# A change to a kernel

A Trainium2 kernel in raw Bass. Each change is traced through the code before it is run; then its result is given, and at the end why.

## The inputs

From the reference program:

~~~python
D_MODEL = 1024
BATCH = 1
SEQ = 256
DEPTH = 2
DEC_BATCH = 1
DEC_SEQ = 64
PAST_LEN = 512
CHUNK = 64
EPS = 1e-6
NEG_INF = -1e30
POOL_WINDOWS = (2, 4, 8, 16)
POOL_GROUPS = 4
POOL_GROUP_DIM = D_MODEL // 8
POOL_WIDTH = POOL_GROUPS * POOL_GROUP_DIM
POOL_HIST = 16 - 1
SWA_HEADS = 8
SWA_KV_HEADS = 2
SWA_HEAD_DIM = 64
SWA_GROUP = SWA_HEADS // SWA_KV_HEADS
SWA_WIDTH = SWA_HEADS * SWA_HEAD_DIM
SWA_KV_WIDTH = SWA_KV_HEADS * SWA_HEAD_DIM
WINDOW = 128
WINDOW_CHUNKS = WINDOW // CHUNK
BAND = WINDOW + CHUNK
NUM_BUCKETS = 32
MAX_DISTANCE = 128
MLA_HEADS = 8
MLA_NOPE_DIM = 64
MLA_ROPE_DIM = 32
MLA_QK_DIM = MLA_NOPE_DIM + MLA_ROPE_DIM
MLA_V_DIM = 64
MLA_Q_LORA = 384
MLA_KV_LORA = 256
MLA_WIDTH = MLA_HEADS * MLA_V_DIM
ROPE_THETA = 10000.0
Q_BLOCK = 128
N_BRANCH = 3
D_FF = -(-8 * D_MODEL // (3 * 256)) * 256
OFF_SWA_Q = POOL_WIDTH
OFF_SWA_K = OFF_SWA_Q + SWA_WIDTH
OFF_SWA_V = OFF_SWA_K + SWA_KV_WIDTH
OFF_MLA_Q = OFF_SWA_V + SWA_KV_WIDTH
~~~

The reference program's inputs, by name, type and shape:

~~~text
x_prompt: float32 [1, 256, 1024]
x_sample: float32 [1, 64, 1024]
cache_mla_latent: float32 [2, 1, 512, 256]
cache_mla_krope: float32 [2, 1, 512, 32]
cache_swa_k: float32 [2, 1, 128, 2, 64]
cache_swa_v: float32 [2, 1, 128, 2, 64]
state_pool: float32 [2, 1, 15, 512]
rel_bias: float32 [32, 8]
norm_mix: float32 [2, 1024]
w_in: float32 [2, 1024, 5024]
pool_w: float32 [2, 4, 128, 128]
pool_scale: float32 [2, 512]
swa_q_norm: float32 [2, 64]
swa_k_norm: float32 [2, 64]
swa_sink: float32 [2, 8]
mla_q_norm: float32 [2, 384]
mla_w_qup: float32 [2, 384, 768]
mla_kv_norm: float32 [2, 256]
mla_w_kvup: float32 [2, 256, 1024]
mla_qk_q_norm: float32 [2, 96]
mla_qk_k_norm: float32 [2, 96]
w_branch_pool: float32 [2, 512, 1024]
w_branch_swa: float32 [2, 512, 1024]
w_branch_mla: float32 [2, 512, 1024]
w_out: float32 [2, 1024, 1024]
norm_ffn: float32 [2, 1024]
w_gate_up: float32 [2, 1024, 5632]
w_down: float32 [2, 2816, 1024]
~~~

## The kernel

This version passes the check below. Parts that the changes do not touch are left out, as marked.

~~~python
import math
from contextlib import ExitStack
import concourse.bass as bass
import numpy as np
from concourse import mybir
F32 = mybir.dt.float32
F32R = mybir.dt.float32r
ALU = mybir.AluOpType
ACT = mybir.ActivationFunctionType
AX = mybir.AxisListType
ds = bass.ds
DEPTH, D, SEQ, DEC, PAST = 2, 1024, 256, 64, 512
T = SEQ + DEC
KC = D // 128
DFF = 2816
FC = DFF // 128
EPS = 1e-6
CHUNK, WINDOW, BAND = 64, 128, 192
MH, QK, NOPE, ROPE = 8, 96, 64, 32
NKEY = SEQ + DEC + PAST
KP = NKEY // 2
SK = (DEC + PAST) // 2
KB = -(-NKEY // 128)
POOLS = (2, 4, 8, 16)
HIST = 15
FULLW = HIST + SEQ + HIST + DEC
MSCALE = 1.0 / math.sqrt(QK)
U_KV, U_KR, U_QL, U_KVK, U_KVV, U_POOL, U_SK, U_SV, U_SQ, U_PW, U_QUP, U_GATE, U_MERGE, U_OUT, U_FFN, U_DOWN = (
    0, 2, 3, 6, 7, 8, 12, 13, 14, 18, 19, 22, 46, 58, 66, 110)
NU = 132
RING = 4
LEAD = 3
EARLY = 6
WARM = 5
T_KV, T_KR, T_QL, T_POOL, T_SK, T_SV, T_SQ, T_TV, T_PY, T_Q, T_ATT, T_MERGE, T_FFN = (
    0, 2, 3, 6, 10, 11, 12, 16, 18, 22, 30, 71, 87)
NT = 131
ITEMS, SW_ITEMS = 9, 5
BR_GATES = 12
def gate_unit(g):
    return U_GATE + (g if g < BR_GATES else BR_GATES + 3 * (g - BR_GATES))
def branch_unit(b, r):
    return U_GATE + BR_GATES + 3 * r + 1 + b
def gate_tile(g):
    if g < BR_GATES:
        return T_ATT + g + (0 if g < 2 else (g - 2) // 2)
    return T_ATT + BR_GATES + SW_ITEMS + 6 * (g - BR_GATES)
def branch_tile(b, m):
    return T_ATT + BR_GATES + SW_ITEMS + 6 * (m // 2) + 1 + 2 * b + m % 2
def item_tile(i):
    return T_ATT + (4 + 3 * i if i < SW_ITEMS else BR_GATES + SW_ITEMS + 6 * (i - SW_ITEMS) + 5)
N_KV, N_Q, N_SWK, NNORM = 0, 1, 2, 3
NSTAT = NNORM + 2
C_MIX, C_FFN, C_PS, C_SWQ, C_SWK, C_MQ, C_MKV, C_GQ, C_GK, C_SINK, NPAR = 0, 8, 16, 20, 21, 22, 25, 27, 28, 29, 33
K_ONES, K_BLK, K_ID, K_TAB, K_COR, K_EPS, K_ROW, K_NEG, NCST = 0, 128, 256, 384, 704, 768, 770, 898, 962
VBLK = [(0, 128), (64, 128), (256, 128), (128, 64), (192, 64), (384, 64)]
SWA = [(0, 64, 0, None), (0, 128, 0, None), (0, 192, 0, 3), (64, 192, 1, 4), (256, 192, 2, 5)]
class Signals:
    def __init__(self, sem):
        self.x_in = [sem(f"x_in{i}") for i in range(3)]
        self.warm_zero = sem("warm_zero")
        self.par_in = sem("par_in")
        self.cst_in = sem("cst_in")
# ... lines 64 to 81 left out
        self.tile_full = sem("tile_full")
        self.tile_free = sem("tile_free")
# ... lines 84 to 135 left out
        self.pt_copied_act = sem("pt_copied_act")
        self.yp_high = sem("yp_high")
        self.ya_high = sem("ya_high")
# ... lines 139 to 157 left out
def trunk(nc, w_all, x_in, par_in, cst_in, rb_in, oh_in, lat_in, kr_in, swk_in, swv_in, hist_in,
          y_out, lat_out, kr_out, k_out, v_out, pool_out, scratch):
    base = [(nc.sbuf_base + 63) // 64 * 64]
    def at(name, shape, dt, offset):
        return nc.alloc_sbuf_tensor_at(name, shape, dt, offset=offset)
    def size(shape):
        return int(np.prod(shape[1:])) * 4
    def sb(name, shape, dt=F32):
        t = at(name, shape, dt, base[0])
        base[0] += (size(shape) + 31) // 32 * 32
        return t
    X = sb("X", [128, KC, T])
    AH = sb("AH", [128, KC, T], F32R)
    AL = sb("AL", [128, KC, T], F32R)
    raw = sb("raw", [128, RING, 1024])
    WH = sb("WH", [128, RING, 1024], F32R)
    WL = sb("WL", [128, RING, 1024], F32R)
# ... lines 175 to 187 left out
    SQ = at("SQ", [128, 4, T], F32, r0)
# ... lines 189 to 191 left out
    Kt = sb("Kt", [98, MH, NKEY])
    V = sb("V", [128, 7, 512])
    rQ = base[0]
    Q = sb("Q", [98, MH, T])
    rz = base[0]
    qw = sb("qw", [128, 2, 5, 128])
    P2 = sb("P2", [64, 512])
    base[0] = rz + 10240
    Kn = at("Kn", [128, 2, MH, QK], F32, rz)
    sqn = at("sqn", [128, 2, 512], F32, rz + 2 * MH * QK * 4)
    Vs = sb("Vs", [128, 6, 128])
    kT = sb("kT", [128, 448])
    qsr = at("qsr", [128, 4, T], F32, rQ)
    kvr = at("kvr", [128, 2, T], F32, rQ)
    qlr = at("qlr", [128, 3, T], F32, rQ + 4 * T * 4)
    Pm = at("Pm", [128, 1408], F32, rz)
    PTm = at("PTm", [128, 1408], F32, rz + 1408 * 4)
    BH = at("BH", [128, KC, T], F32R, r1)
    BL = at("BL", [128, KC, T], F32R, r1 + KC * T * 4)
# ... lines 211 to 216 left out
    G = sb("G", [128, 16, T])
    yAH = sb("yAH", [128, 8, T], F32R)
    yAL = sb("yAL", [128, 8, T], F32R)
    Ps = sb("Ps", [128, 4, BAND])
    PTs = sb("PTs", [128, 512])
# ... lines 222 to 240 left out
    vT = at("vT", [128, 448], F32, o)
# ... lines 242 to 259 left out
    psum = nc.alloc_psum_tensor("psum", [128, 8, 512], F32)
    s = Signals(nc.alloc_semaphore)
    raw_ready = [nc.alloc_semaphore(f"raw_ready{i}") for i in range(RING)]
    DVE_STEPS, POOL_STEPS = 40, 10
    def tbank(t):
        return 4 + t % 4
    def kbank(kb):
        return 4 + 2 * (kb % 2)
    def key0(kb):
        return min(kb * 128, NKEY - 128)
    def col(c, l, rows=slice(0, 128), n=1):
        return par[rows, ds(l * NPAR + c, n)]
    ones = cst[:, K_ONES:K_ONES + 128]
    blk = cst[:, K_BLK:K_BLK + 128]
    ident = cst[:, K_ID:K_ID + 128]
# ... lines 275 to 278 left out
    MASKED = QK + 2
    NEG = -1e30
# ... lines 281 to 303 left out
            t = T_POOL + u - U_POOL
        elif u >= U_KVK:
            return (s.v_full if u == U_KVV else s.kn_full), l * KB + KB
        else:
            t = u
        return s.tile_full, l * NT + t + 1
    ctx = ExitStack()
    block = ctx.enter_context(nc.Block())
    @block.sync
    def _(sp):
        sp.dma_start(raw[:, 0, :], w_all[0]).then_inc(raw_ready[0], 16)
        sp.dma_start(par[:, 0:DEPTH * NPAR], par_in).then_inc(s.par_in, 16)
        sp.dma_start(rb[:], rb_in).then_inc(s.rb_in, 16)
# ... lines 317 to 321 left out
        for i in range(1, EARLY):
            for q in range(RING):
# ... lines 324 to 328 left out
                if n < 8:
                    if n == 0:
                        sp.wait_ge(s.brel_copied, 1)
                    sp.dma_start(scratch.rearrange("h (q r) -> h q r", r=257)[n:n + 1, :, 0:255],
                                 brel[n:n + 1, None, 0:255].to_broadcast([1, 64, 255])).then_inc(s.brel_out, 16)
                    continue
                n -= 8
# ... lines 336 to 338 left out
                src = scratch[n, 63:63 + 64 * 256].rearrange("(q r) -> q r", q=64)[:, 0:BAND]
                sp.dma_start(bias[t % 2 * 64:t % 2 * 64 + 64, 2 * kv + t // 2, :], src).then_inc(s.bias_in, 16)
        with sp.Fori(EARLY, DEPTH * NU // RING) as i:
            for q in range(RING):
# ... lines 343 to 356 left out
    def _(pe):
        mm = nc.tensor.matmul
        def products(out, slot, c0, cols, high, low, first, last):
            mm(out, WH[:, slot, c0:c0 + cols], high, start=first, stop=False)
            mm(out, WH[:, slot, c0:c0 + cols], low, start=False, stop=False)
            return mm(out, WL[:, slot, c0:c0 + cols], high, start=False, stop=last)
        def open_tile(l, t):
            if T_POOL <= t < T_POOL + 4:
                pe.wait_ge(s.v_ready if t % 2 else s.kn_ready, l * KB + KB - (1 if t < T_POOL + 2 else 0))
            elif t >= 4:
                pe.wait_ge(s.tile_free, l * NT + t - 3)
        def dense(l, u, t):
            open_tile(l, t)
            pe.wait_ge(s.split_ready, l * NU + u + 1)
            out = psum[:, tbank(t), 0:T]
            for k in range(KC):
                last = products(out, u % RING, k * 128, 128, AH[:, k, :], AL[:, k, :], k == 0, k == KC - 1)
            last.then_inc(s.tile_full, 1)
# ... lines 375 to 391 left out
        def stat_bank(l, idx):
            if idx >= 4:
                pe.wait_ge(s.std_ready, l * NSTAT + idx - 3)
            return idx % 4
        def stat_one(l, n, sem, value, mat, rows, sq, width):
            b = stat_bank(l, n + 1)
            pe.wait_ge(sem, value)
            mm(psum[0:rows, b, 0:width], mat, sq, start=True, stop=True).then_inc(s.stat_full, 1)
        def stat_mix(l, which):
            b = stat_bank(l, 0 if which == 0 else NSTAT - 1)
            pe.wait_ge(s.cst_in, 16)
            pe.wait_ge(s.brel_copied, 1)
            pe.wait_ge(s.sq_used, 16 * l + 8 * which + 8)
            mm(psum[:, b, 0:T], ones, ssum[:], start=True, stop=True).then_inc(s.stat_full, 1)
        def turn_rope(l):
            for kb in range(KB):
                last = nc.tensor.transpose(psum[:, 3, kb * ROPE:(kb + 1) * ROPE],
                                           krT[64:96, key0(kb):key0(kb) + 128], ident[64:96, 64:96])
            last.then_inc(s.kr_turned, 1)
# ... lines 411 to 452 left out
        def scores(l, i):
# ... lines 454 to 457 left out
                pe.wait_ge(s.stat_applied, l * NNORM + N_SWK + 1)
                pe.wait_ge(s.cache_k, 16 * l + 16)
            if i == SW_ITEMS:
                pe.wait_ge(s.tile_free, l * NT + T_Q + MH)
                pe.wait_ge(s.mask_rows, 7 * l + 7)
            if i < 5:
                k0, nk, _, _ = SWA[i]
                for tp in range(2):
                    for kv in range(2):
                        rows = slice(kv * 64, kv * 64 + 64)
                        last = mm(psum[:, kv, tp * BAND:tp * BAND + nk],
                                  qw[rows, tp, i, :],
                                  kT[rows, k0:k0 + nk], start=True, stop=True)
                last.then_inc(s.s_full, 1)
                return
            for j in range(2):
                for hq in range(2):
                    h = 2 * (i - 5) + hq
                    mm(psum[hq * 64:hq * 64 + 64, 2 + j, 0:SK], Q[0:QK, h, SEQ:T],
                       Kt[0:QK, h, SEQ + j * SK:SEQ + (j + 1) * SK], start=True, stop=True)
            for hq in range(2):
                h = 2 * (i - 5) + hq
                for b, c0, nk in ((0, 0, 128), (1, 128, 256)):
                    last = mm(psum[:, hq, c0:c0 + nk], Q[0:MASKED, h, b * 128:b * 128 + 128], Kt[0:MASKED, h, 0:nk],
                              start=True, stop=True)
            last.then_inc(s.s_full, 1)
        def turn(l, i):
            if i == 0:
                pe.wait_ge(s.mq_root, l + 1)
            pe.wait_ge(s.p_norm, l * ITEMS + i + 1)
            tr = nc.tensor.transpose
            if i < 5:
                second = SWA[i][3]
                for t in range(4):
                    last = tr(psum[:, 2, t * 128:t * 128 + 128], Ps[:, t, 0:128], ident)
                if second is not None:
                    for t in range(4):
                        last = tr(psum[0:64, 3, t * 128:t * 128 + 128], Ps[:, t, 128:192], ident)
            else:
                for hq in range(2):
                    for b in range(3):
                        tr(psum[:, hq, b * 128:b * 128 + 128], Pm[:, hq * 384 + b * 128:hq * 384 + b * 128 + 128], ident)
                for kk in range(4):
                    tr(psum[:, 2, kk * 128:kk * 128 + 128], Pm[:, 768 + kk * 128:896 + kk * 128], ident)
                last = tr(psum[:, 3, 0:128], Pm[:, 1280:1408], ident)
            last.then_inc(s.pt_full, 1)
        def values(l, i):
            t = item_tile(i)
            open_tile(l, t)
            pe.wait_ge(s.pt_copied, l * ITEMS + i + 1)
            b = tbank(t)
            if i == 0:
                pe.wait_ge(s.tile_free, l * NT + T_TV + 2)
            if i < 5:
                _, _, first, second = SWA[i]
                out = [psum[kv * 64:kv * 64 + 64, b, 0:256].rearrange("p (t q) -> p t q", t=4) for kv in range(2)]
                if second is not None:
                    pe.wait_ge(s.pt_copied_act, 7 * l + i - 1)
                for kv in range(2):
                    p1 = PTs[:, kv * 256:kv * 256 + 256].rearrange("k (t q) -> k t q", t=4)
                    last = mm(out[kv], Vs[:, first, kv * 64:kv * 64 + 64], p1, start=True, stop=second is None)
                if second is not None:
                    for kv in range(2):
                        p2 = P2[:, kv * 256:kv * 256 + 256].rearrange("k (t q) -> k t q", t=4)
                        last = mm(out[kv], Vs[0:64, second, kv * 64:kv * 64 + 64], p2, start=False, stop=True)
            else:
                pe.wait_ge(s.pt_copied_act, 7 * l + i - 1)
                if i == SW_ITEMS:
                    pe.wait_ge(s.pad_rows, l + 1)
                rows = [slice(0, 64), slice(64, 128)]
                cols = [slice((2 * (i - 5) + hq) * 64, (2 * (i - 5) + hq) * 64 + 64) for hq in range(2)]
# ... lines 529 to 540 left out
        def gate(l, g):
            dense(l, gate_unit(g), gate_tile(g))
        def branch(l, u, t, yh, yl, k0):
            pe.wait_ge(s.split_ready, l * NU + u + 1)
            for m2 in range(2):
                open_tile(l, t + m2)
                for k in range(4):
                    last = products(psum[:, tbank(t + m2), 0:T], u % RING, (4 * m2 + k) * 128, 128,
                                    yh[:, k0 + k, :], yl[:, k0 + k, :], k == 0, k == 3)
                last.then_inc(s.tile_full, 1)
        def ffn_pair(l, j, q0):
            for q in (q0, q0 + 1):
                t = T_FFN + q
                pe.wait_ge(s.tile_free, l * NT + j * 4 + (t - 3))
                pe.wait_ge(s.split_ready, l * NU + j * 4 + (U_FFN + q + 1))
                slot = (U_FFN + q) % RING
                for k in range(KC):
                    last = products(psum[:, tbank(t), 0:T], slot, k * 128, 128, AH[:, k, :], AL[:, k, :],
                                    k == 0, k == KC - 1)
                last.then_inc(s.tile_full, 1)
        pe.wait_ge(s.warm_zero, 1)
        for _ in range(WARM):
            mm(psum[:, tbank(3), 0:T], ssum[:, 0:128], ssum[:], start=True, stop=True)
        pe.wait_ge(s.rb_in, 32)
        mm(psum[0:8, 0, 0:256], rb[:], onehot[:], start=True, stop=True).then_inc(s.brel_mm, 1)
        for l in range(DEPTH):
            two_dense(l, U_KV, (tbank(T_KV), tbank(T_KV + 1)), AH, AL, s.h_ready, 16 * l, s.tile_full,
# ... lines 568 to 598 left out
                    last.then_inc(s.stat_full, 1)
            pe.wait_ge(s.tile_free, l * NT + T_SV + 1)
            pe.wait_ge(s.cache_v, 16 * l + 16)
            for half in range(2):
                t = T_TV + half
                open_tile(l, t)
                for e in range(4 * half, 4 * half + 4 - 2 * half):
                    c0, n = VBLK[e]
                    n = min(128, 448 - c0)
                    last = nc.tensor.transpose(psum[0:n, tbank(t), (e % 4) * 128:(e % 4) * 128 + 128],
                                               vT[:, c0:c0 + n], ident)
                last.then_inc(s.tile_full, 1)
            pe.wait_ge(s.std_ready, l * NSTAT + NSTAT - 1)
            for tp in range(2):
                pe.wait_ge(s.sq_swq, 4 * l + 2 * tp + 2)
                for i in range(SW_ITEMS):
                    c = 32 + 4 * i + tp
# ... lines 616 to 704 left out
    def _(act):
        A = nc.scalar.activation
        def high(l, u):
            act.wait_ge(raw_ready[u % RING], (l * (NU // RING) + u // RING + 1) * 16)
            if u >= RING:
                act.wait_ge(*used(l, u - RING))
            nc.scalar.copy(WH[:, u % RING, :], raw[:, u % RING, :]).then_inc(s.high_ready, 1)
        def norm_chunk(l, which, k, high=True, square=True):
            if high:
                act.wait_ge(s.x_ready, 16 * l + 8 * which + k + 1)
                A(AH[:, k, :], X[:, k, :], ACT.Copy, scale=col((C_MIX, C_FFN)[which] + k, l)).then_inc(s.h_high, 1)
            if square:
                if k >= 4:
                    act.wait_ge(s.sq_used, 16 * l + 8 * which + k - 3)
                A(SQ[:, k % 4, :], X[:, k, :], ACT.Square).then_inc(s.sq_ready, 1)
        def window_query(l, t):
            act.wait_ge(s.tile_free, l * NT + T_SQ + t + 1)
            A(sqw[:, t // 2, :, t % 2 * 64:t % 2 * 64 + 64], qsr[:, t, :].rearrange("p (c q) -> p c q", c=5), ACT.Square) \
                .then_inc(s.sq_swq, 1)
            A(qw[:, t // 2, :, t % 2 * 64:t % 2 * 64 + 64], qsr[:, t, :].rearrange("p (c q) -> p c q", c=5), ACT.Copy,
              scale=col(C_SWQ, l)).then_inc(s.qz_ready, 1)
        def root(l, n, rows, width, count, e=eps):
            idx = n + 1
            act.wait_ge(s.stat_full, l * NSTAT + idx + 1)
            if n == 0:
                act.wait_ge(s.rstd_ready, 2 * l + 1)
            if n >= 2:
                act.wait_ge(s.stat_applied, l * NNORM + n - 1)
            A(stdk[0:rows, n % 2, 0:width], psum[0:rows, idx % 4, 0:width], ACT.Sqrt, scale=1.0 / count,
              bias=e[0:rows]).then_inc(s.std_ready, 1)
        def rope_rows(l):
            act.wait_ge(s.kr_turned, l + 1)
            src = psum[:, 3, 0:KB * ROPE].rearrange("p (b d) -> p b d", b=KB)
            nc.scalar.copy(krn[:], src).then_inc(s.kr_rows, 1)
            A(krs[:], src, ACT.Square).then_inc(s.kr_square, 1)
        def key_square(l, kb):
            act.wait_ge(s.kn_full, l * KB + kb + 1)
            if kb >= 2:
                act.wait_ge(s.k_ssq, l * KB + kb - 1)
            A(sqn[:, kb % 2, :], psum[:, kbank(kb), :], ACT.Square).then_inc(s.k_square, 1)
        def value_copy(l, kb):
            n = 128 if kb < KB - 1 else 64
            act.wait_ge(s.v_full, l * KB + kb + 1)
            nc.scalar.copy(V[0:n, kb, :], psum[128 - n:128, kbank(kb) + 1, :]).then_inc(s.v_ready, 1)
        def key_root(l, kb):
            if kb == 0:
                act.wait_ge(s.kr_mean, l + 1)
            act.wait_ge(s.k_ssq, l * KB + kb + 1)
            A(rk[:, kb, :], ssq[:, kb, :], ACT.Sqrt, scale=1.0 / QK, bias=krm[:, 1, kb:kb + 1]).then_inc(s.k_std, 1)
        def key_columns(l, kb):
            c = 0 if kb < KB - 1 else 64
            if kb == 0:
                act.wait_ge(s.gains, l + 1)
            act.wait_ge(s.kt_full, 2 * (l * KB + kb) + 1)
            A(Kt[0:QK, 0:4, key0(kb) + c:key0(kb) + 128],
              psum[0:QK, 0, :].rearrange("p (h n) -> p h n", h=4)[:, :, c:128], ACT.Copy,
              scale=kgain[0:QK]).then_inc(s.kt_act, 1)
        def query_sine(l, h):
            act.wait_ge(s.q_turned, 8 * l + h + 1)
            nc.scalar.copy(Q[64:96, h, :], psum[96:128, tbank(T_Q + h), 0:T]).then_inc(s.q_plain, 1)
        def root_stream(l, which):
            idx = 0 if which == 0 else NSTAT - 1
            act.wait_ge(s.stat_full, l * NSTAT + idx + 1)
            A(stdk[:, 0, 0:T], psum[:, idx % 4, 0:T], ACT.Sqrt, scale=1.0 / D, bias=eps).then_inc(s.std_ready, 1)
        def gate_tanh(l, g):
            act.wait_ge(s.tile_free, l * NT + gate_tile(g) + 1)
            A(G[:, g, :], G[:, g, :], ACT.Tanh, scale=0.5).then_inc(s.gate_ready, 1)
        def softmax_exp(l, i):
            act.wait_ge(s.s_sub, l * ITEMS + i + 1)
            if i < 5:
                nk = SWA[i][1]
                A(small[:, 12:16], small[:, 8:12], ACT.Exp)
                for t in range(4):
                    ins = A(Ps[:, t, 0:nk], Ps[:, t, 0:nk], ACT.Exp, bias=small[:, 4 + t:5 + t],
                            accum_out=small[:, 16 + t:17 + t])
                ins.then_inc(s.p_ready, 1)
                return
            c = 5 * (i - SW_ITEMS)
# ... lines 783 to 786 left out
              bias=small[:, 28:29], accum_out=small[:, 12:13]).then_inc(s.p_ready, 1)
        def turned(l, i):
            if i < 2:
                return
            act.wait_ge(s.pt_full, l * ITEMS + i + 1)
            if i < SW_ITEMS:
                nc.scalar.copy(P2[:], psum[0:64, 3, :]).then_inc(s.pt_copied_act, 1)
                return
            nc.scalar.copy(PTm[:, 768:1280], psum[:, 2, :])
            nc.scalar.copy(PTm[:, 1280:1408], psum[:, 3, 0:128]).then_inc(s.pt_copied_act, 1)
        def branch_high(l, i):
            act.wait_ge(s.tile_full, l * NT + item_tile(i) + 1)
            if i < 5:
                out = yAH[:, 0:4, i * 64:i * 64 + 64]
                src = psum[:, tbank(item_tile(i)), 0:256].rearrange("p (t q) -> p t q", t=4)
            else:
                out, src = yAH[:, i - 1, :], psum[:, tbank(item_tile(i)), 0:T]
            nc.scalar.copy(out, src).then_inc(s.ya_high, 1)
        def ffn_high(l, j, f_off):
            act.wait_ge(s.fp_ready, l * FC + j * 2 + (f_off + 1))
            A(actH[:, ds(j * 2 + f_off, 1), :].rearrange("p a n -> p (a n)"), fp[:, f_off % 2, :], ACT.Copy,
              scale=0.5).then_inc(s.act_high, 1)
        def ffn_pair(l, j, p, first=False):
            for q in (2 * p, 2 * p + 1):
                if first and q == 0:
                    high(l, U_FFN + LEAD)
                    root_stream(l, 1)
                else:
                    u = U_FFN + q + LEAD
                    act.wait_ge(raw_ready[u % RING], (l * (NU // RING) + j + (u // RING + 1)) * 16)
                    act.wait_ge(s.tile_full, l * NT + j * 4 + (T_FFN + q))
                    nc.scalar.copy(WH[:, u % RING, :], raw[:, u % RING, :]).then_inc(s.high_ready, 1)
                if q == 2 * p:
                    if not (first and p == 0):
# ... lines 821 to 829 left out
        act.wait_ge(raw_ready[0], 16)
        nc.scalar.copy(WH[:, 0, :], raw[:, 0, :]).then_inc(s.high_ready, 1)
        act.wait_ge(s.par_in, 16)
        for k in range(4):
# ... lines 834 to 836 left out
        act.wait_ge(raw_ready[1], 16)
        nc.scalar.copy(WH[:, 1, :], raw[:, 1, :]).then_inc(s.high_ready, 1)
        act.wait_ge(s.x_in[2], 16)
        for k in range(2, 4):
            norm_chunk(0, 0, k, high=False)
        act.wait_ge(raw_ready[2], 16)
        nc.scalar.copy(WH[:, 2, :], raw[:, 2, :]).then_inc(s.high_ready, 1)
        for l in range(DEPTH):
            for k in range(4, KC):
# ... lines 846 to 855 left out
            if l > 0:
                act.wait_ge(s.out_k, 2 * 16 * l)
            act.dma_start(kT[:, 256:384], lay(swk_in).rearrange("a p n -> (a p) n")).then_inc(s.cache_k, 16)
            act.dma_start(vT[:, 256:384], lay(swv_in).rearrange("a p n -> (a p) n")).then_inc(s.cache_v, 16)
            root_stream(l, 0)
            high(l, 4)
# ... lines 862 to 1000 left out
    def _(dve):
        v = nc.vector
        TT, STT = v.tensor_tensor, v.scalar_tensor_tensor
        step = [0]
        def link(l, ins):
            ins.then_inc(s.dve_step, 1)
            step[0] += 1
            dve.wait_ge(s.dve_step, l * DVE_STEPS + step[0])
        def low(l, u):
            dve.wait_ge(s.high_ready, l * NU + u + 1)
            TT(WL[:, u % RING, :], raw[:, u % RING, :], WH[:, u % RING, :].bitcast(F32), ALU.subtract) \
                .then_inc(s.split_ready, 1)
        def full_tile(l, t):
            dve.wait_ge(s.tile_full, l * NT + t + 1)
            return psum[:, tbank(t), :]
        def scaled(l, t, out):
            p = full_tile(l, t)
            TT(out, p[:, 0:T], rstd[:], ALU.mult).then_inc(s.tile_free, 1)
        def norm_low(l, which, k):
            dve.wait_ge(s.h_high, 16 * l + 8 * which + k + 1)
            STT(AL[:, k, :], X[:, k, :], col((C_MIX, C_FFN)[which] + k, l), AH[:, k, :].bitcast(F32),
                ALU.mult, ALU.subtract).then_inc(s.h_ready, 1)
        def stream_rstd(l, which):
            dve.wait_ge(s.std_ready, l * NSTAT + (1 if which == 0 else NSTAT))
            v.reciprocal(rstd[:], stdk[:, 0, 0:T]).then_inc(s.rstd_ready, 1)
            dve.wait_ge(s.rstd_ready, 2 * l + which + 1)
        def recip(l, n, rows, width):
            dve.wait_ge(s.std_ready, l * NSTAT + n + 2)
            r = stdk[0:rows, n % 2, 0:width]
            link(l, v.reciprocal(r, r))
            return r
        def rope_mean(l):
            dve.wait_ge(s.kr_square, l + 1)
            v.tensor_reduce(krm[:, 0, :], krs[:], AX.X, ALU.add).then_inc(s.kr_sum, 1)
            dve.wait_ge(s.kr_sum, l + 1)
            v.tensor_scalar(krm[:, 1, :], krm[:, 0, :], 1.0 / QK, EPS, ALU.mult, ALU.add).then_inc(s.kr_mean, 1)
        def key_scale(l, kb):
            dve.wait_ge(s.k_square, l * KB + kb + 1)
            v.tensor_reduce(ssq[:, kb, :], sqn[:, kb % 2, :].rearrange("p (h d) -> p h d", h=MH), AX.X, ALU.add) \
                .then_inc(s.k_ssq, 1)
            dve.wait_ge(s.k_std, l * KB + kb + 1)
            v.reciprocal(rk[:, kb, :], rk[:, kb, :]).then_inc(s.k_recip, 1)
            dve.wait_ge(s.k_recip, l * KB + kb + 1)
            TT(Kn[:, kb % 2, :, 0:NOPE], psum[:, kbank(kb), :].rearrange("p (h d) -> p h d", h=MH),
               rk[:, kb, :, None].to_broadcast([128, MH, NOPE]), ALU.mult).then_inc(s.kn_ready, 1)
        def key_columns(l, kb):
            c = 0 if kb < KB - 1 else 64
            if kb == 0:
                dve.wait_ge(s.gains, l + 1)
            dve.wait_ge(s.kt_full, 2 * (l * KB + kb) + 2)
            v.tensor_scalar(Kt[0:QK, 4:8, key0(kb) + c:key0(kb) + 128],
                            psum[0:QK, 1, :].rearrange("p (h n) -> p h n", h=4)[:, :, c:128],
                            kgain[0:QK], None, ALU.mult).then_inc(s.kt_dve, 1)
        def merged_low(l, m):
            dve.wait_ge(s.m_high, 8 * l + m + 1)
            STT(BL[:, m, :], msum[:, m % 2, :], 0.5, BH[:, m, :].bitcast(F32), ALU.mult, ALU.subtract) \
                .then_inc(s.m_ready, 1)
        def branch_low(l, i):
            t = item_tile(i)
            dve.wait_ge(s.ya_high, l * ITEMS + i + 1)
            if i < 5:
                yh, yl = yAH[:, 0:4, i * 64:i * 64 + 64], yAL[:, 0:4, i * 64:i * 64 + 64]
                src = psum[:, tbank(t), 0:256].rearrange("p (t q) -> p t q", t=4)
            else:
                yh, yl, src = yAH[:, i - 1, :], yAL[:, i - 1, :], psum[:, tbank(t), 0:T]
            TT(yl, src, yh.bitcast(F32), ALU.subtract).then_inc(s.tile_free, 1)
        def gate_out(l, g):
            p = full_tile(l, gate_tile(g))
            TT(G[:, g, :], p[:, 0:T], rstd[:], ALU.mult).then_inc(s.tile_free, 1)
        def softmax_start(l, i):
            dve.wait_ge(s.s_full, l * ITEMS + i + 1)
            if i < 5:
                nk = SWA[i][1]
                sink = sink2[:]
                P = Ps[:, :, 0:nk]
# ... lines 1076 to 1081 left out
                v.tensor_scalar(small[:, 4:8], small[:, 24:28], -1.0, None, ALU.mult)
                TT(small[:, 8:12], sink, small[:, 24:28], ALU.subtract).then_inc(s.s_sub, 1)
                return
            if i == SW_ITEMS:
# ... lines 1086 to 1091 left out
        def softmax_end(l, i):
            dve.wait_ge(s.p_ready, l * ITEMS + i + 1)
            if i < 5:
                nk = SWA[i][1]
                P = Ps[:, :, 0:nk]
# ... lines 1097 to 1099 left out
                link(l, v.reciprocal(small[:, 20:24], small[:, 20:24]))
                TT(P, P, small[:, 20:24, None].to_broadcast([128, 4, nk]), ALU.mult).then_inc(s.p_norm, 1)
                return
            link(l, v.reciprocal(small[:, 16:21], small[:, 8:13]))
            for k, (p0, n) in enumerate(((0, 128), (384, 128), (128, 256), (512, 256), (768, 576))):
                ins = v.tensor_scalar(Pm[:, p0:p0 + n], Pm[:, p0:p0 + n], small[:, 16 + k:17 + k], None, ALU.mult)
            ins.then_inc(s.p_norm, 1)
        def mask_rows(l, n):
            rows = slice(QK, MASKED)
# ... lines 1109 to 1119 left out
            else:
                ins = v.memset(Q[rows, :, 64:256].rearrange("p h (a c) -> p h a c", a=3)[:, :, 0:3:2, :], 0.0)
            ins.then_inc(s.mask_rows, 1)
        def turned(l, i):
            dve.wait_ge(s.pt_full, l * ITEMS + i + 1)
            if i < 5:
                ins = v.tensor_copy(PTs[:], psum[:, 2, :])
            else:
                ins = v.tensor_copy(PTm[:, 0:768].rearrange("p (a n) -> p a n", a=2), psum[:, 0:2, 0:384])
            ins.then_inc(s.pt_copied, 1)
        def branch_out(l, b, m):
            p = full_tile(l, branch_tile(b, m))
            dve.wait_ge(s.gate_ready, 24 * l + 8 * b + m + 1)
            G_ = G[:, 8 * b + m, :]
            STT(G_, G_, 1.0, p[:, 0:T], ALU.add, ALU.mult).then_inc(s.tile_free, 1)
        def query_sum(l, h):
            dve.wait_ge(s.q_plain, 8 * l + h + 1)
            TT(Q[64:96, h, :], psum[64:96, tbank(T_Q + h), 0:T], Q[64:96, h, :], ALU.add).then_inc(s.tile_free, 1)
        def ffn_product(l, j, f_off):
            p = f_off % 2
            dve.wait_ge(s.ab_ready, l * FC + j * 2 + (f_off + 1))
            dve.wait_ge(s.th_ready, l * FC + j * 2 + (f_off + 1))
            STT(fp[:, p, :], fth[:, p, :], 1.0, fab[:, p, :], ALU.add, ALU.mult).then_inc(s.fp_ready, 1)
        def ffn_low(l, j, f_off):
            dve.wait_ge(s.fp_ready, l * FC + j * 2 + (f_off + 1))
            dve.wait_ge(s.act_high, l * FC + j * 2 + (f_off + 1))
            STT(actL[:, ds(j * 2 + f_off, 1), :].rearrange("p a n -> p (a n)"), fp[:, f_off % 2, :], 0.5,
                actH[:, ds(j * 2 + f_off, 1), :].rearrange("p a n -> p (a n)").bitcast(F32),
                ALU.mult, ALU.subtract).then_inc(s.act_ready, 1)
        def ffn_pair(l, j, p, first=False):
# ... lines 1150 to 1163 left out
        def first_low(u):
            dve.wait_ge(s.high_ready, u + 1)
            TT(WL[:, u, :], raw[:, u, :], WH[:, u, :].bitcast(F32), ALU.subtract).then_inc(s.split_ready, 1)
# ... lines 1167 to 1176 left out
        for l in range(DEPTH):
# ... lines 1178 to 1201 left out
            dve.wait_ge(s.ckv_high, l + 1)
            TT(ckvL[:, :, 0:T], ckv[:, :, 0:T], ckvH[:, :, 0:T].bitcast(F32), ALU.subtract).then_inc(s.ckv_ready, 1)
            scaled(l, T_QL + 1, qlr[:, 1, :])
            scaled(l, T_QL + 2, qlr[:, 2, :])
# ... lines 1206 to 1210 left out
            for q in range(10):
# ... lines 1212 to 1218 left out
                elif q < 6:
                    out = kT if q == 4 else vT
                    p = full_tile(l, T_POOL + q)
                    TT(out[:, 0:SEQ], p[:, 0:SEQ], rstd[:, 0:SEQ], ALU.mult)
                    TT(out[:, 384:448], p[:, SEQ:T], rstd[:, SEQ:T], ALU.mult).then_inc(s.tile_free, 1)
                else:
                    scaled(l, T_POOL + q, qsr[:, q - 6, :])
                if q == 0:
                    key_columns(l, KB - 1)
                    r = recip(l, N_Q, 128, T)
                    for c in range(3):
                        ins = STT(qlr[:, c, :], qlr[:, c, :], col(C_MQ + c, l), r, ALU.mult, ALU.mult)
                    ins.then_inc(s.stat_applied, 1)
                    dve.wait_ge(s.split_ready, l * NU + U_POOL + LEAD + 1)
                if q < 8:
                    low(l, U_POOL + q + 1 + LEAD)
                if 3 <= q < 7:
# ... lines 1236 to 1240 left out
                    for a, b, n in ((HIST, 0, SEQ), (2 * HIST + SEQ, SEQ, DEC)):
                        ins = STT(tR[:, g % 3, b:b + n], ws[:, a:a + n], 1.0 / POOLS[g], full[:, g, a:a + n],
                                  ALU.mult, ALU.subtract)
                    ins.then_inc(s.d_ready, 1)
                if 1 <= q < 5:
                    mask_rows(l, q - 1)
                if q == 5:
                    v.memset(V[64:128, 6, :], 0.0).then_inc(s.pad_rows, 1)
                if q == 1:
                    dve.wait_ge(s.cq_high, l + 1)
                    TT(cqL[:], qlr[:], cqH[:].bitcast(F32), ALU.subtract).then_inc(s.cq_ready, 3)
                if 5 <= q < 9:
                    g = q - 5
                    dve.wait_ge(s.d_high, 4 * l + g + 1)
                    TT(dL[:, g, :], tR[:, g % 3, :], dH[:, g, :].bitcast(F32), ALU.subtract).then_inc(s.d_low, 1)
            for half in range(2):
                p = full_tile(l, T_TV + half)
                if half == 0:
                    v.tensor_copy(Vs[:, 0:3, :], p[:, 0:384].rearrange("p (e c) -> p e c", e=3))
                    v.tensor_copy(Vs[0:64, 3, :], p[0:64, 384:512]).then_inc(s.tile_free, 1)
                else:
                    v.tensor_copy(Vs[0:64, 4:6, :], p[0:64, 0:256].rearrange("p (e c) -> p e c", e=2)) \
                        .then_inc(s.tile_free, 1)
            dve.wait_ge(s.swq_root, l + 1)
            link(l, v.reciprocal(rw[:], rw[:]))
            for g in range(4):
                dve.wait_ge(s.yp_high, 4 * l + g + 1)
                STT(yPL[:, g, :], psum[:, tbank(T_PY + g), 0:T], col(C_PS + g, l), yPH[:, g, :].bitcast(F32),
                    ALU.mult, ALU.subtract).then_inc(s.tile_free, 1)
            r = recip(l, N_SWK, 128, T)
            STT(kT[:, 0:SEQ], kT[:, 0:SEQ], col(C_SWK, l), r[:, 0:SEQ], ALU.mult, ALU.mult)
# ... lines 1272 to 1277 left out
            for h in range(MH):
                p = full_tile(l, T_Q + h)
                TT(p[64:128, 0:T], p[64:128, 0:T], tab[64:128], ALU.mult).then_inc(s.q_turned, 1)
                if h > 0:
                    query_sum(l, h - 1)
# ... lines 1283 to 1357 left out
        def link(l, ins):
            ins.then_inc(s.pool_step, 1)
            step[0] += 1
            pool.wait_ge(s.pool_step, l * POOL_STEPS + step[0])
        def sum_squares(l, which, k0=1, k1=KC):
            c = 16 * l + 8 * which
            for k in range(k0, k1):
                pool.wait_ge(s.sq_ready, c + k + 1)
                if k == 1:
                    g_.tensor_tensor(ssum[:], SQ[:, 0, :], SQ[:, 1, :], ALU.add).then_inc(s.sq_used, 2)
                else:
                    pool.wait_ge(s.sq_used, c + k)
                    g_.tensor_tensor(ssum[:], ssum[:], SQ[:, k % 4, :], ALU.add).then_inc(s.sq_used, 1)
        def low(l, u):
            pool.wait_ge(s.high_ready, l * NU + u + 1)
            g_.tensor_tensor(WL[:, u % RING, :], raw[:, u % RING, :], WH[:, u % RING, :].bitcast(F32), ALU.subtract) \
                .then_inc(s.split_ready, 1)
        def ab(l, j, p):
            pool.wait_ge(s.tile_free, l * NT + j * 4 + (T_FFN + 2 * p + 2))
            g_.tensor_tensor(fab[:, p, :], fa[:, p, :], fb[:, p, :], ALU.mult).then_inc(s.ab_ready, 1)
# ... lines 1378 to 1438 left out
def kernel(x_prompt, x_sample, cache_mla_latent, cache_mla_krope, cache_swa_k, cache_swa_v,
# ... lines 1440 to 1445 left out
    def tiles(w):
        k, m = w.shape
        return w.reshape(k // 128, 128, m // 128, 128).transpose(2, 0, 1, 3)
    def units(ts):
        n = -(-len(ts) // 8)
        out = np.zeros((8 * n, 128, 128), np.float32)
        out[:len(ts)] = ts
        return out.reshape(n, 8, 128, 128).transpose(0, 2, 1, 3).reshape(n, 128, 1024)
    def by_m(w):
        return units(tiles(w).reshape(-1, 128, 128))
# ... lines 1456 to 1487 left out
    def cols(g):
        return a32(g).reshape(-1, 128).T
    par = np.zeros((128, DEPTH, NPAR), np.float32)
    for l in range(DEPTH):
# ... lines 1492 to 1494 left out
        par[:, l, C_SWQ] = np.tile(a32(swa_q_norm[l]), 2)
        par[:, l, C_SWK] = np.tile(a32(swa_k_norm[l]), 2)
# ... lines 1497 to 1543 left out
    args = [nc.dram_tensor(k, a.shape, F32, kind="ExternalInput").ap() for k, a in arrays.items()]
    args += [nc.dram_tensor(k, shape, F32, kind="ExternalOutput").ap() for k, shape in outs.items()]
    args.append(nc.dram_tensor("scratch", (8, 64 * 257), F32, kind="Internal").ap())
# ... lines 1547 to 1558 left out
~~~

## The check

Each version is built for the chip and then run in the instruction-level simulator with its race detector on. The run must end, and the outputs must be finite and agree with the reference within bounds. A version can fail by a data race, a semaphore race, a deadlock, NaN or inf, wrong values, a read of memory that it has not written, or a refusal by the build. The simulator fills memory that was never written with NaN and refuses most reads of bytes that still belong to an earlier tile.

## Change 1, to the kernel above

~~~diff
--- before.py
+++ after.py
@@ -53,8 +53,8 @@
 NSTAT = NNORM + 2
 C_MIX, C_FFN, C_PS, C_SWQ, C_SWK, C_MQ, C_MKV, C_GQ, C_GK, C_SINK, NPAR = 0, 8, 16, 20, 21, 22, 25, 27, 28, 29, 33
 K_ONES, K_BLK, K_ID, K_TAB, K_COR, K_EPS, K_ROW, K_NEG, NCST = 0, 128, 256, 384, 704, 768, 770, 898, 962
-VBLK = [(0, 128), (64, 128), (256, 128), (128, 64), (192, 64), (384, 64)]
-SWA = [(0, 64, 0, None), (0, 128, 0, None), (0, 192, 0, 3), (64, 192, 1, 4), (256, 192, 2, 5)]
+VBLK = (0, 64, 128, 256, 320)
+SWA = [(0, 64, 0, 0, None), (0, 128, 0, 0, None), (0, 192, 0, 1, 0), (64, 192, 1, 2, 1), (256, 192, 3, 4, 2)]
 class Signals:
     def __init__(self, sem):
         self.x_in = [sem(f"x_in{i}") for i in range(3)]
@@ -195,11 +195,12 @@
     Q = sb("Q", [98, MH, T])
     rz = base[0]
     qw = sb("qw", [128, 2, 5, 128])
-    P2 = sb("P2", [64, 512])
+    P2 = sb("P2", [128, 256])
+    V2 = sb("V2", [128, 3, 128])
     base[0] = rz + 10240
     Kn = at("Kn", [128, 2, MH, QK], F32, rz)
     sqn = at("sqn", [128, 2, 512], F32, rz + 2 * MH * QK * 4)
-    Vs = sb("Vs", [128, 6, 128])
+    Vs = sb("Vs", [128, 5, 128])
     kT = sb("kT", [128, 448])
     qsr = at("qsr", [128, 4, T], F32, rQ)
     kvr = at("kvr", [128, 2, T], F32, rQ)
@@ -307,6 +308,10 @@
         else:
             t = u
         return s.tile_full, l * NT + t + 1
+    def window_out(i, tp):
+        b = tbank(item_tile(i))
+        out = psum[:, b, tp * 128:tp * 128 + 128] if SWA[i][4] is None else psum[:, (3, b)[tp], 0:128]
+        return out.rearrange("p (h q) -> p h q", h=2)
     ctx = ExitStack()
     block = ctx.enter_context(nc.Block())
     @block.sync
@@ -461,13 +466,13 @@
                 pe.wait_ge(s.tile_free, l * NT + T_Q + MH)
                 pe.wait_ge(s.mask_rows, 7 * l + 7)
             if i < 5:
-                k0, nk, _, _ = SWA[i]
+                k0, nk, _, _, _ = SWA[i]
                 for tp in range(2):
-                    for kv in range(2):
-                        rows = slice(kv * 64, kv * 64 + 64)
-                        last = mm(psum[:, kv, tp * BAND:tp * BAND + nk],
-                                  qw[rows, tp, i, :],
-                                  kT[rows, k0:k0 + nk], start=True, stop=True)
+                    for h in range(2):
+                        for kv in range(2):
+                            rows, half = slice(kv * 64, kv * 64 + 64), slice(h * 64, h * 64 + 64)
+                            last = mm(psum[half, kv, tp * BAND:tp * BAND + nk], qw[rows, tp, i, half],
+                                      kT[rows, k0:k0 + nk], start=True, stop=True)
                 last.then_inc(s.s_full, 1)
                 return
             for j in range(2):
@@ -487,12 +492,15 @@
             pe.wait_ge(s.p_norm, l * ITEMS + i + 1)
             tr = nc.tensor.transpose
             if i < 5:
-                second = SWA[i][3]
+                second = SWA[i][4]
                 for t in range(4):
-                    last = tr(psum[:, 2, t * 128:t * 128 + 128], Ps[:, t, 0:128], ident)
+                    k0 = 64 if second is not None and t % 2 else 0
+                    last = tr(psum[:, 2, t * 128:t * 128 + 128], Ps[:, t, k0:k0 + 128], ident)
                 if second is not None:
-                    for t in range(4):
-                        last = tr(psum[0:64, 3, t * 128:t * 128 + 128], Ps[:, t, 128:192], ident)
+                    flat = Ps[:].rearrange("p t k -> p (t k)")
+                    for kv in range(2):
+                        c = 2 * kv * BAND + 128
+                        last = tr(psum[:, 3, kv * 128:kv * 128 + 128], flat[:, c:c + 128], ident)
             else:
                 for hq in range(2):
                     for b in range(3):
@@ -509,17 +517,24 @@
             if i == 0:
                 pe.wait_ge(s.tile_free, l * NT + T_TV + 2)
             if i < 5:
-                _, _, first, second = SWA[i]
-                out = [psum[kv * 64:kv * 64 + 64, b, 0:256].rearrange("p (t q) -> p t q", t=4) for kv in range(2)]
-                if second is not None:
+                first, second = SWA[i][2:4], SWA[i][4]
+                dims = [slice(kv * 64, kv * 64 + 64) for kv in range(2)]
+                if second is None:
+                    for kv in range(2):
+                        last = mm(psum[dims[kv], b, 0:256], Vs[:, first[0], dims[kv]], PTs[:, kv * 256:kv * 256 + 256],
+                                  start=True, stop=True)
+                else:
                     pe.wait_ge(s.pt_copied_act, 7 * l + i - 1)
-                for kv in range(2):
-                    p1 = PTs[:, kv * 256:kv * 256 + 256].rearrange("k (t q) -> k t q", t=4)
-                    last = mm(out[kv], Vs[:, first, kv * 64:kv * 64 + 64], p1, start=True, stop=second is None)
-                if second is not None:
-                    for kv in range(2):
-                        p2 = P2[:, kv * 256:kv * 256 + 256].rearrange("k (t q) -> k t q", t=4)
-                        last = mm(out[kv], Vs[0:64, second, kv * 64:kv * 64 + 64], p2, start=False, stop=True)
+                    for tp in range(2):
+                        rows = slice(tp * 64, tp * 64 + 64)
+                        for kv in range(2):
+                            mm(psum[dims[kv], (3, b)[tp], 0:128], V2[rows, second, dims[kv]],
+                               P2[rows, kv * 128:kv * 128 + 128], start=True, stop=False)
+                    for tp in range(2):
+                        for kv in range(2):
+                            c = (2 * kv + tp) * 128
+                            last = mm(psum[dims[kv], (3, b)[tp], 0:128], Vs[:, first[tp], dims[kv]],
+                                      PTs[:, c:c + 128], start=False, stop=True)
             else:
                 pe.wait_ge(s.pt_copied_act, 7 * l + i - 1)
                 if i == SW_ITEMS:
@@ -602,11 +617,8 @@
             for half in range(2):
                 t = T_TV + half
                 open_tile(l, t)
-                for e in range(4 * half, 4 * half + 4 - 2 * half):
-                    c0, n = VBLK[e]
-                    n = min(128, 448 - c0)
-                    last = nc.tensor.transpose(psum[0:n, tbank(t), (e % 4) * 128:(e % 4) * 128 + 128],
-                                               vT[:, c0:c0 + n], ident)
+                for e, c0 in enumerate((VBLK[0:3], VBLK[3:5])[half]):
+                    last = nc.tensor.transpose(psum[:, tbank(t), e * 128:e * 128 + 128], vT[:, c0:c0 + 128], ident)
                 last.then_inc(s.tile_full, 1)
             pe.wait_ge(s.std_ready, l * NSTAT + NSTAT - 1)
             for tp in range(2):
@@ -790,18 +802,18 @@
                 return
             act.wait_ge(s.pt_full, l * ITEMS + i + 1)
             if i < SW_ITEMS:
-                nc.scalar.copy(P2[:], psum[0:64, 3, :]).then_inc(s.pt_copied_act, 1)
+                nc.scalar.copy(P2[:], psum[:, 3, 0:256]).then_inc(s.pt_copied_act, 1)
                 return
             nc.scalar.copy(PTm[:, 768:1280], psum[:, 2, :])
             nc.scalar.copy(PTm[:, 1280:1408], psum[:, 3, 0:128]).then_inc(s.pt_copied_act, 1)
         def branch_high(l, i):
             act.wait_ge(s.tile_full, l * NT + item_tile(i) + 1)
             if i < 5:
-                out = yAH[:, 0:4, i * 64:i * 64 + 64]
-                src = psum[:, tbank(item_tile(i)), 0:256].rearrange("p (t q) -> p t q", t=4)
-            else:
-                out, src = yAH[:, i - 1, :], psum[:, tbank(item_tile(i)), 0:T]
-            nc.scalar.copy(out, src).then_inc(s.ya_high, 1)
+                for tp in range(2):
+                    ins = nc.scalar.copy(yAH[:, 2 * tp:2 * tp + 2, i * 64:i * 64 + 64], window_out(i, tp))
+                ins.then_inc(s.ya_high, 1)
+                return
+            nc.scalar.copy(yAH[:, i - 1, :], psum[:, tbank(item_tile(i)), 0:T]).then_inc(s.ya_high, 1)
         def ffn_high(l, j, f_off):
             act.wait_ge(s.fp_ready, l * FC + j * 2 + (f_off + 1))
             A(actH[:, ds(j * 2 + f_off, 1), :].rearrange("p a n -> p (a n)"), fp[:, f_off % 2, :], ACT.Copy,
@@ -1059,11 +1071,12 @@
             t = item_tile(i)
             dve.wait_ge(s.ya_high, l * ITEMS + i + 1)
             if i < 5:
-                yh, yl = yAH[:, 0:4, i * 64:i * 64 + 64], yAL[:, 0:4, i * 64:i * 64 + 64]
-                src = psum[:, tbank(t), 0:256].rearrange("p (t q) -> p t q", t=4)
+                for tp in range(2):
+                    yh, yl = (y[:, 2 * tp:2 * tp + 2, i * 64:i * 64 + 64] for y in (yAH, yAL))
+                    ins = TT(yl, window_out(i, tp), yh.bitcast(F32), ALU.subtract)
             else:
-                yh, yl, src = yAH[:, i - 1, :], yAL[:, i - 1, :], psum[:, tbank(t), 0:T]
-            TT(yl, src, yh.bitcast(F32), ALU.subtract).then_inc(s.tile_free, 1)
+                ins = TT(yAL[:, i - 1, :], psum[:, tbank(t), 0:T], yAH[:, i - 1, :].bitcast(F32), ALU.subtract)
+            ins.then_inc(s.tile_free, 1)
         def gate_out(l, g):
             p = full_tile(l, gate_tile(g))
             TT(G[:, g, :], p[:, 0:T], rstd[:], ALU.mult).then_inc(s.tile_free, 1)
@@ -1257,10 +1270,13 @@
                 p = full_tile(l, T_TV + half)
                 if half == 0:
                     v.tensor_copy(Vs[:, 0:3, :], p[:, 0:384].rearrange("p (e c) -> p e c", e=3))
-                    v.tensor_copy(Vs[0:64, 3, :], p[0:64, 384:512]).then_inc(s.tile_free, 1)
+                    v.tensor_copy(V2[0:64, 0:2, :], p[64:128, 128:384].rearrange("p (e c) -> p e c", e=2))
+                    v.tensor_copy(V2[64:128, 0:2, :], p[0:64, 0:256].rearrange("p (e c) -> p e c", e=2)) \
+                        .then_inc(s.tile_free, 1)
                 else:
-                    v.tensor_copy(Vs[0:64, 4:6, :], p[0:64, 0:256].rearrange("p (e c) -> p e c", e=2)) \
-                        .then_inc(s.tile_free, 1)
+                    v.tensor_copy(Vs[:, 3:5, :], p[:, 0:256].rearrange("p (e c) -> p e c", e=2))
+                    v.tensor_copy(V2[0:64, 2, :], p[64:128, 128:256])
+                    v.tensor_copy(V2[64:128, 2, :], p[0:64, 0:128]).then_inc(s.tile_free, 1)
             dve.wait_ge(s.swq_root, l + 1)
             link(l, v.reciprocal(rw[:], rw[:]))
             for g in range(4):
~~~

### Trace

1. Hunks in order.
- Constants: `VBLK` becomes five starts, and `SWA` rows become (k0, nk, first0, first1, second).
- Space: `P2` becomes [128,256], `V2` [128,3,128] is new, `Vs` shrinks to 5 blocks.
- New helper `window_out(i, tp)`: bank b, or banks 3 and b.
- `scores`: each window matmul splits into two 64-column halves, banks 0 and 1.
- `turn`: tp=1 transposes keys 64:192, and bank 3 takes two [128,128] blocks.
- `values`: outputs for i=2..4 go to bank 3 (tp=0) and bank b (tp=1), reading `V2`, `P2`, `Vs`, `PTs`.
- vT transposes: three blocks, then two.
- ACT: `P2` copy, `branch_high`. DVE: `branch_low`, and copies into `Vs` and `V2`.

2. Space at rz. `qw` is 2·5·128·4 = 5120 B, `P2` 1024 B, giving 6144, and `V2` 1536 B, giving 7680. `base[0] = rz + 10240` follows, so nothing spills. `Vs` is 2560 B, down from 3072, so the total falls.

3. Aliases of `V2` at [6144, 7680). `Kn` ends at 2·8·96·4 = 6144, so it does not touch it. `sqn` is [6144, 10240). Could a late key square meet a V2 write? The DVE reduces `sqn` in `key_scale` after `k_square`, and `key_columns(l, KB - 1)` comes at q==0, before the T_TV copies on the same queue. The DVE link through `k_ssq` and `k_recip` means those reads have ended. `PTm` is [5632, 11264): the item 5 copy in `turned` writes over V2. It waits for `pt_full` of item 5. The old `P2` at [5120, 7168) was read by values(4) and lay under the same write, and `V2` is read by the same values(4). Lines 211 to 216 are left out, so another alias there cannot be excluded.

4. `Pm` is [0, 5632) and covers P2's bytes 5120 to 5632, columns 0:128. softmax_start(5) writes there after `s_full` of item 5. The old P2 held those columns also, read by values(4), so PE must already issue scores(5) after values(4), or be ordered otherwise in lines not printed. This fact matters in step 9.

5. Window scores. For tp, h, kv the operand is `qw[rows, tp, i, half]`, [64,64], and the output `psum[half, kv, ...]` is [64,nk] at partition 0 or 64. Row tile kv maps to bank kv, so two row tiles never write one bank. Each group is single and `start=True`, so clearing bits loses nothing. The position (h·64+q, kv, tp·192+k) equals the old one.

6. Turn, i=2. Index t = 2kv+tp. Bank 2 receives keys 0:128 for t=0,2 and 64:192 for t=1,3. The flat slices start at c=128 and c=512. The first holds t=0 keys 128:192 then t=1 keys 0:64, and the second does so for t=2 and t=3. Bounds: 512+128 = 640 ≤ 768. Transposed, partitions 0:64 hold tp=0 and 64:128 hold tp=1. nk is 192 in all three such items, so all of Ps is written. Items 0 and 1 keep the former 0:128 read.

7. V blocks. Half 0 yields starts 0, 64, 128 in columns 0:384; half 1 yields 256, 320, and 320+128 = 448 is vT's end. Item 2 needs keys 0:128 and 64:192: Vs 0, 1. V2[0:64,0] is block 1 rows 64:128, keys 128:192; V2[64:128,0] is block 0 rows 0:64, keys 0:64. Item 3: Vs 1, 2; V2 slot 1 holds keys 192:256 and 64:128. Item 4: Vs 3, 4; V2 slot 2 holds block 4's 384:448 and block 3's 256:320. Each tp covers its 192 keys once. The DVE reads PSUM at start 64 and writes SBUF at start 0, one tensor input, fp32. ACT already shifts partitions in `value_copy`; the Trainium skill states no rule against a shift for DVE, and whole 64-partition halves are used.

8. Values, i=2. Waits: `pt_copied` and `pt_copied_act` ≥ 7l+1, so banks 2 and 3 are drained before bank 3 is overwritten. Rows 0:64 go to bank 3, rows 64:128 to bank b, so the concurrent row tiles use separate banks, which the Trainium skill's PSUM page demands. Then K=128 matmuls with `start=False` add into the same columns. kv halves lie in separate quadrants, so each `start=True` clears only its own bits. No other group is opened before the add. `window_out` reads cols h·64+q and yAH t=2tp+h: same order as before. For items 0 and 1, columns 0:256 split as tp·128. The last `ins` carries the one increment, and the earlier instruction is ahead on an in-order queue.

9. Who protects bank 3 after values(i)? It is read by `branch_high` and then by `branch_low`, whose end is `tile_free`. The next PE writer is turn(i+1) for i=2,3, whose printed wait is `p_norm`. If DVE runs branch_low(i) before softmax_end(i+1), the `p_norm` value covers both reads, because branch_low itself waits for `ya_high`. That DVE order is in lines left out. For i=4 the next writer is scores(5), `psum[..., 2 + j, 0:SK]` with j=1. Printed waits at SW_ITEMS are `tile_free` T_Q+MH and `mask_rows`. T_Q+MH = 30, while item 4's tile is T_ATT+16 = 46, so that wait does not cover it. Lines 454 to 457 of `scores` and the PE call order are left out.

10. Could intervening tiles close this? `open_tile(t)` needs tile t−4 free; tile 46 is covered only at tile 50, `branch_tile(1, 0)`. `split_ready` waits for gates after item 4 could cover it too, if the `low` that they wait for follows branch_low(4). Neither call order is printed, so this place is neither a proven race nor closed.

11. Other neighbours: the P2 copy for i+1 waits for `pt_full`, which follows values(i) on PE. PTs is handled likewise. V2 has its writers before its readers through `pe.wait_ge(s.tile_free, l * NT + T_TV + 2)` at i==0.

12. Weighing. The arithmetic, layouts, accumulation and V2's initialisation close on printed lines. The riskiest new access is bank 3 as an output, held until branch_low. Turn rests on `p_norm` and scores(5) on call order that is not shown. No printed line proves a conflict, so the forecast leans narrowly to a pass, with a race on PSUM bank 3 as the alternative.

Verdict before the run: it passes the check (chance of passing: 57 in 100).

### Result

The version failed with a data race.

~~~text
PsumBankConflict: PSUM bank conflict (core 0): Activation READ(psum) and the earlier PE WRITE(psum) both use PSUM bank 3, partitions 0-31, and nothing orders them: the earlier instruction is PE instruction #1078 and engine Activation is only synchronized with PE instructions through #1075.
Prior Instruction I-1526 :  PE Matmult out=[dt.float32@psum_set+1536:[[4096, 64], [1, 288]]] in=[dt.float32@Kt_70_set+544:[[6656, 96], [1, 288]], dt.float32@Q_72_set+256:[[2560, 96], [1, 64]]] start_tensor_calc=True stop_tensor_calc=True tile_size=(128, 64) tile_position=(0, 0) 
Current Instruction I-6812 : ACT TensorCopy wait:S[tile_full]>=47 out=[dt.float32r@yAH_93_set+256:[[2560, 128], [320, 2], [1, 64]]] in=[dt.float32@psum_set+1536:[[4096, 128], [1, 128]]] 
~~~

## Trying a fix

Step 9 left this hazard open: after values(4), PE #1078 is scores(5) with j=1 on bank 3, while ACT's `branch_high(4)`, waiting for `tile_full` 47, is synchronized only through #1075. `(3, b)[tp]` set it off; keeping the output in ring bank b adds no wait.

~~~diff
--- before.py
+++ after.py
@@ -311,6 +311,5 @@
     def window_out(i, tp):
         b = tbank(item_tile(i))
-        out = psum[:, b, tp * 128:tp * 128 + 128] if SWA[i][4] is None else psum[:, (3, b)[tp], 0:128]
-        return out.rearrange("p (h q) -> p h q", h=2)
+        return psum[:, b, tp * 128:tp * 128 + 128].rearrange("p (h q) -> p h q", h=2)
     ctx = ExitStack()
     block = ctx.enter_context(nc.Block())
@@ -529,10 +528,9 @@
                         rows = slice(tp * 64, tp * 64 + 64)
                         for kv in range(2):
-                            mm(psum[dims[kv], (3, b)[tp], 0:128], V2[rows, second, dims[kv]],
+                            mm(psum[dims[kv], b, tp * 128:tp * 128 + 128], V2[rows, second, dims[kv]],
                                P2[rows, kv * 128:kv * 128 + 128], start=True, stop=False)
-                    for tp in range(2):
                         for kv in range(2):
                             c = (2 * kv + tp) * 128
-                            last = mm(psum[dims[kv], (3, b)[tp], 0:128], Vs[:, first[tp], dims[kv]],
+                            last = mm(psum[dims[kv], b, tp * 128:tp * 128 + 128], Vs[:, first[tp], dims[kv]],
                                       PTs[:, c:c + 128], start=False, stop=True)
             else:
~~~

Bank 3 then holds only transposes, drained before `values`, and both readers use bank b, guarded by `open_tile`. Each tp group closes before the next `start=True` clears bits in its bank, so no sum is lost. Between the row tiles at 0:64 and 64:128 stands a 128-row matmul on the same columns. Counts and space stay unchanged, and no wait can deadlock. A stricter row-tile check, or an alias of `V2` in left-out lines, is the remaining risk; a pass is likely. Chance of passing: 86 in 100.

The patched version failed with a data race.

~~~text
PsumBankConflict: PSUM bank conflict (core 0): PE WRITE(psum) and the earlier PE WRITE(psum) both use PSUM bank 4, partitions 0-31, and nothing orders them: the earlier instruction is PE instruction #936 and engine PE is only synchronized with PE instructions through #927. PSUM collision: two Tensor Engine matmuls from different row tiles (stationary operands at SBUF partitions 0 and 64, tiling mode 64x64) write the same PSUM bank quadrant (partitions 0-63 and 0-63) without ordering. The PE array runs different row tiles of one tiling mode concurrently; on trn2 this is NRT error 1004 (PSUM_COLLISION) at 4 or more fp32 columns per matmul and silently wrong sums at 1-2 columns. Order the two with a semaphore wait, or put them on different banks. (neuron-cc's scheduler fences such pairs, in a pass concourse does not run; Tile serializes the accesses to each PSUM bank.)
[cut]
~~~

### A second try, on top of the first

The first fault is gone, since bank 3 holds no output any more, but the first patch fell short: it put two row tiles into one bank. Item 2 has tile 40, so `tbank` gives bank 4. PE #936 is likely the tp=0 matmul with `V2[0:64]`; the tp=1 matmul with `V2[64:128]` writes the same quadrants, and PE is synchronized only through #927. Both are 64x64 tiles, so disjoint columns and a 128-row matmul between them give no order that the race detector credits. Items 3 and 4 share the slip. A repair has to supply a completed semaphore between the halves. A new `window_half`, raised by the last tp=0 `V2` matmul and awaited before tp=1, does so without bringing bank 3 back or depending on unprinted DVE order.

~~~diff
--- before.py
+++ after.py
@@ -82,4 +82,5 @@
         self.tile_full = sem("tile_full")
         self.tile_free = sem("tile_free")
+        self.window_half = sem("window_half")
         self.stat_full = sem("stat_full")
         self.std_ready = sem("std_ready")
@@ -527,7 +528,11 @@
                     for tp in range(2):
                         rows = slice(tp * 64, tp * 64 + 64)
+                        if tp == 1:
+                            pe.wait_ge(s.window_half, 3 * l + i - 1)
                         for kv in range(2):
-                            mm(psum[dims[kv], b, tp * 128:tp * 128 + 128], V2[rows, second, dims[kv]],
-                               P2[rows, kv * 128:kv * 128 + 128], start=True, stop=False)
+                            last = mm(psum[dims[kv], b, tp * 128:tp * 128 + 128], V2[rows, second, dims[kv]],
+                                      P2[rows, kv * 128:kv * 128 + 128], start=True, stop=False)
+                        if tp == 0:
+                            last.then_inc(s.window_half, 1)
                         for kv in range(2):
                             c = (2 * kv + tp) * 128
~~~

Items 2, 3 and 4 raise `window_half` once each per layer, and the awaited values 3l+1, 3l+2 and 3l+3 match. The increment stands ahead of the wait on the same queue, so no deadlock follows, and completion in order covers both kv matmuls of tp=0. Later users of the ring bank wait for `tile_free`. One more semaphore is spent, and left-out lines may hold another fault behind this one; a pass is likely. Chance of passing: 87 in 100.

The patched version passed the check.

The run confirms that bank b holds both halves without a reported conflict once `window_half` separates them; the patched version was not run on a chip. That cures both faults. It gives up the overlap of the two `V2` row tiles and the change's output in bank 3. The first forecast's "Bank 3 then holds only transposes" is false: `scores` writes `2 + j` there for items 5 to 8. The second try's "A repair has to supply a completed semaphore" is too strict: the message also allows different banks. Which matmul #936 is remains unproven.

## Why change 1 failed

TensorE may write a quadrant (32 partitions) of a PSUM bank only when no other engine is reading that bank and quadrant, so its last reader there must have ended first. The message and the Trainium skill's page on PSUM give this rule. Before the change, `values` wrote item 4 only to its ring bank, and bank 3's last reader, the `P2` copy, was covered by `pt_copied_act`. The ring bank itself is released through `tile_free`, which `branch_low` raises after `ya_high`.

The first patch met a second rule: two TensorE writes from different row tiles of one tiling mode into one bank and quadrant need a completion wait or an explicit drain between them, or different banks. The change had met it with two banks, and the kernel before it used rows 0:64 alone for the short matmuls.

By that page a TensorE write that meets a ScalarE read in one bank and quadrant raises PSUM_COLLISION and corrupts the read; the matmul can also replace the unread result. Colliding row tiles raise the same error at 4 or more columns per matmul; at 1 to 2 columns the sums are silently wrong. On a chip the result can come out wrong (not run).

The trace in hindsight. Step 9 found the exact pair, and a wait that reaches 30 where item 4 is tile 46. Steps 10 and 12 then let it go with "Neither call order is printed" and "No printed line proves a conflict", in effect assuming that an unseen wait might cover it.

The printed code allowed more. Item 4's output now shares bank 3 with item 5's scores, whichever PE issues first, and no printed wait separates them. `open_tile` reaches tile 46 only at tile 50, and step 4 had already leaned towards scores(5) after values(4).

Step 8 names the reason for two banks: the row tiles at 0:64 and 64:128. That reason decided the first try, which merged the banks and relied on a 128-row matmul between the halves.

Step 9's other place, turn(i+1) behind `p_norm`, does not arise in the patched version, where no window output lies in bank 3.

To carry over. When a result moves into a PSUM bank that served as scratch, take its last readers on every engine and find, for each next writer of the same quadrants of that bank, a wait whose count reaches those reads, above all where the loop changes from one kind of item to another. When it moves out again, check which row tiles then share a bank and quadrant.
